# A change to a kernel

A Trainium2 kernel in raw Bass. Each change is traced through the code before it is run; then its result is given, and at the end why.

## The inputs

From the reference program:

~~~python
D_MODEL = 1024
BATCH = 1
SEQ = 256
DEPTH = 1
GRID_W = 64
N_MEM = 256
EPS = 1e-6
ATT_HEADS = 8
ATT_KV_HEADS = 2
ATT_HEAD_DIM = 64
ATT_WIDTH = ATT_HEADS * ATT_HEAD_DIM
KV_WIDTH = ATT_KV_HEADS * ATT_HEAD_DIM
ROPE_THETA = 10000.0
Q_BLOCK = 128
SGU_GROUPS = 4
SGU_WIDTH = 512
SGU_GROUP_CH = SGU_WIDTH // SGU_GROUPS
SGU_CHUNK = 128
IN_COLS = ATT_WIDTH + 2 * KV_WIDTH + 2 * SGU_WIDTH + 2 * D_MODEL
X_HEADS = 4
X_HEAD_DIM = 128
X_WIDTH = X_HEADS * X_HEAD_DIM
N_GROUPS = 4
EXPERTS_PER_GROUP = 4
N_EXPERTS = N_GROUPS * EXPERTS_PER_GROUP
TOP_K = 2
D_EXPERT = 512
DEPTH_2 = 2
N_MIXERS = 2
SB_HEADS = 16
SB_HEAD_DIM = D_MODEL // SB_HEADS
RET_HEADS = 8
RET_QK_DIM = D_MODEL // RET_HEADS
RET_V_DIM = 2 * RET_QK_DIM
RET_CHUNK = 128
ROPE_BASE = 10000.0
N_EXPERTS_2 = 16
EXPERTS_PER_GROUP_2 = N_EXPERTS_2 // N_GROUPS
D_EXPERT_2 = D_MODEL // 2
N_SB = (DEPTH_2 + 1) // 2
N_RET = DEPTH_2 // 2
DEEPNORM_ALPHA = (2 * DEPTH_2) ** 0.25
LN_EPS = 1e-5
def setup_inputs(seed=0):
    out = dict(first_inputs(seed))
    for name, value in second_inputs(seed + 1).items():
        if name != "x":
            out[name + "_2"] = value
    return out
def setup_inputs(seed=0):
    import zlib
    import numpy as np
    out = dict(_drawn_inputs(seed))
    spreads = {}
    factors = {'b_rg': 2.683, 'ret_gn_g_2': 8.0, 'router_b_2': 8.0}
    for name, (base, spread) in spreads.items():
        noise = np.random.default_rng([zlib.crc32(name.encode()), seed]).standard_normal(out[name].shape)
        drawn = base * np.exp(spread * noise) if base else spread * noise
        out[name] = __import__('jax').numpy.asarray(drawn.astype(out[name].dtype))
    for name, factor in factors.items():
        out[name] = (out[name] * factor).astype(out[name].dtype)
    return out
~~~

## The kernel

This version passes the check below. Parts that the changes do not touch are left out, as marked.

~~~python
from contextlib import ExitStack
import concourse.bass as bass
import numpy as np
from concourse import mybir
F32 = mybir.dt.float32
F32R = mybir.dt.float32r
I32 = mybir.dt.int32
U32 = mybir.dt.uint32
ALU = mybir.AluOpType
ACT = mybir.ActivationFunctionType
AX = mybir.AxisListType.X
P = 128
SEQ = 256
NT = SEQ // P
D = 1024
KC = D // P
PAN = 4096
RING = 6
DRING = 3
QUARTERS = 4
CAP = 64
NE = 16
# ... lines 23 to 31 left out
C_ID, C_NEGU, C_NEG1, C_CAUSAL, C_NEGMASK, C_ONES, C_SLOT = [i * P for i in range(7)]
# ... lines 33 to 40 left out
TURN_COLS = P + 32
CST_COLS = C_STRIP + 20
# ... lines 43 to 74 left out
def build(nc, A, out, stop, final_ready):
    ctx = ExitStack()
    def sb(name, shape, dt=F32):
        return ctx.enter_context(nc.sbuf_tensor(name, shape, dt))
    sems = {}
    def S(name):
        if name not in sems:
            sems[name] = ctx.enter_context(nc.semaphore(name))
        return sems[name]
    ring_lo = sb("ring_lo", [P, DRING, PAN])
    with nc.sbuf_tensor("ring_hi", [P, RING - DRING, PAN], F32) as ring_hi:
# ... lines 86 to 97 left out
    with nc.sbuf_tensor("hT", [P, KC, SEQ], F32) as hT:
        pass
    with nc.sbuf_tensor("XTH", [P, KC, SEQ], F32R) as XTH:
        pass
    YLS = sb("YLS", [P, 3, 512], F32R)
    XROWS = sb("XROWS", [P, 512])
    ZR, ZT = 8960, 11264
    with nc.sbuf_tensor("Z", [P, 12288], F32) as Z:
        pass
    with nc.sbuf_tensor("Z_before_SELQ", [P, 2560], F32):
        with nc.sbuf_tensor("SELQ", [P, NT, 4 * CAP], F32R) as SELQ:
            with nc.sbuf_tensor("TURN", [P, NT, TURN_COLS], F32R) as TURNER:
                pass
    ROH, ROL = sb("ROH", [P, KC, SEQ], F32R), sb("ROL", [P, KC, SEQ], F32R)
    sb("Z_low", [P, ZR - 2 * KC * SEQ])
    SELTS = sb("SELTS", [P, 3, SEQ], F32R)
    YHS = sb("YHS", [P, 3, 512], F32R)
    sb("Z_high", [P, 12288 - ZT])
    with nc.sbuf_tensor("XSPLIT", [P, 3, D], F32R) as XSPLIT:
        pass
    DM = sb("DM", [P, 3072])
    AROW = sb("AROW", [P, 2, 256])
    ADT = sb("ADT", [P, 256])
# ... lines 121 to 126 stand in the diff
        pass
    LNG = sb("LNG", [P, 2, D])
    GB = sb("GB", [P, D])
    CST = sb("CST", [P, CST_COLS])
    VT = sb("VT", [P, 2, 96])
    ADA = sb("ADA", [P, 96])
    LNM = sb("LNM", [P, 2, 2, KC])
    FOLD = GQK[:, 9, 32:32 + KC]
    GMOE = sb("GMOE", [P, KC])
# ... lines 136 to 145 left out
    SGB = GB[:, :].rearrange("p (k n) -> p k n", k=2)
    SM = sb("SM", [P, 2, 384])
    CS2 = sb("CS2", [P, 2, SEQ])
    ST = sb("ST", [P, 2, NT, 2, 6])
    MV = sb("MV", [P, 2, NT, 2])
    MS = sb("MS", [P, 2, 20])
    RS = sb("RS", [P, 2, 20])
# ... lines 153 to 160 stand in the diff
    def ada_place(n):
        return (slice(64 * (n % 2), 64 * (n % 2) + 64), slice(0, 256)) if to_moe(n) else (slice(0, P), slice(P * (n % 2), P * (n % 2) + P))
    def cst(at, n=P, rows=slice(0, P)):
        return CST[rows, at:at + n]
    ident = cst(C_ID)
    V_MIX, V_CROSS, V_MEM, V_C, V_GN, V_BS, V_FIN, V_LG, V_LB = 0, 8, 16, 24, 32, 48, 52, 60, 68
# ... lines 167 to 254 left out
    def panel(pe, key, n):
        assert taken[1][progress[1]] == key, key
        progress[1] += 1
        r, landed_at, _ = place[key, 0]
# ... lines 259 to 290 left out
    RT = Z[:, 11264:12288]
    SELX = [zv(2048 + 256 * k, NT, P) for k in range(2)]
    free = [3072 + NT * TURN_COLS]
    def cols(n):
        free[0] += n
        assert free[0] <= ZR
        return Z[:, free[0] - n:free[0]]
    XE = cols(KC * 4 * CAP).rearrange("p (c s) -> p c s", c=KC)
    SG = cols(512)
    YF = [cols(512) for _ in range(2)]
    SGX = cols(512)
    HH = cols(512)
    HT = cols(4 * P).rearrange("p (c s) -> p c s", c=4)
# ... lines 304 to 311 stand in the diff
    RANK = RT[:, 0:32].rearrange("p (t e) -> p t e", t=NT)
    COMB = RT[:, 32:64].rearrange("p (t e) -> p t e", t=NT)
    SELT = RT[:, 64:96].rearrange("p (t e) -> p t e", t=NT)
    RKX = [RT[:, 96 + 8 * k:98 + 8 * k] for k in range(2)]
# ... lines 316 to 325 stand in the diff
            eng.wait_ge(S("moe_" + name), v)
    block = ctx.enter_context(nc.Block())
    NLAYER = sum(1 for k in order if k[0] == "moe")
    MOE_ADA = [(10, 11), (18, 19)]
    @block.tensor
    def _(pe):
        def mm(o, l, r, start, stop):
            return nc.tensor.matmul(o, l, r, start=start, stop=stop, skip_group_check=True)
# ... lines 334 to 411 left out
        def out_project(key, panels, at=0, chunk_ready=None, rows_first=True):
            banks = {(t, h): claim(pe, (key, "o", t, h), "A") for t in range(NT) for h in range(2)}
            def piece(j, q, c0, hi, lo, t):
                first, last = j == 0 and q == 0, j == panels - 1 and q == QUARTERS - 1
# ... lines 416 to 422 left out
            for j in range(panels):
# ... lines 424 to 436 left out
                for q, c0, hi, lo in quarters((key, j), D):
                    if chunk_ready:
                        chunk_ready(at + 4 * j + c0)
                    first, last = j == 0 and q == 0, j == panels - 1 and q == QUARTERS - 1
# ... lines 441 to 520 left out
        for nme, _, w in IN:
# ... lines 522 to 615 left out
        def moe(L):
# ... lines 617 to 619 left out
            acc = []
            def residual_in(t):
                for h in range(2):
                    acc.append(claim(pe, ("y", 0, 2 * t + h), "A"))
                    ins = mm(acc[2 * t + h], ident, X[:, t, 512 * h:512 * h + 512], True, False)
                    if t == 1:
                        ins.then_inc(m(0, ("x_gu", "xdone")[h]), 1)
# ... lines 627 to 646 left out
            else:
                if L == 1:
                    ada_panels_now(16, 17)
                acc = [claim(pe, ("y", L, i), "A") for i in range(4)]
# ... lines 651 to 659 stand in the diff
            mm(o[:, 16:48].rearrange("p (k e) -> p k e", k=2), cst(C_ONES), SELT[:, 0:1, :].broadcast_to([P, 2, 16]), False, False)
            fill(mm(o[:, 32:48], cst(C_ONES), SELT[:, 1, :], False, True), ("rank", L))
            progress[0] += 1
            for b in (B_GU, B_Y, B_XG, B_TR):
                pe.wait_ge(drained[b], uses[b])
            def gather_chunk(bank, c, t, low, start, stop):
                x = (XLR if low else XHR)[t][:, P * c:P * c + P]
                return mm(ps[:, bank, SEQ * (c % 2):SEQ * (c % 2) + SEQ], x, SELQ[:, t, :], start, stop)
# ... lines 668 to 683 left out
            def turn_pair_slots(k):
                bank = (B_XG, B_TR)[k]
# ... lines 686 to 688 left out
            def gather_more(k):
                by4 = src[:, :, :].rearrange("p t (i h j) -> p t h i j", h=2, j=4)
# ... lines 691 to 694 left out
            def turn_more():
                by4 = XROWS[:, :].rearrange("p (i j) -> p j i", j=4)
# ... lines 697 to 714 left out
            def turn_h(bank):
                by4 = HH.rearrange("p (i c) -> p c i", c=4)
# ... lines 717 to 719 left out
            def turn_more_h():
                by4 = HH.rearrange("p (i c) -> p c i", c=4)
# ... lines 722 to 736 left out
            def scatter_half(k, h, last=False):
                for t in range(NT):
                    for y in (YH, YL):
                        ins = mm(acc[2 * t + h], SELT_[k][:, t * P:(t + 1) * P], y[h], False, last and y is YL)
# ... lines 741 to 743 left out
            def scatter_more():
                for t in range(NT):
                    for y in (YH, YL):
                        for h in range(2):
# ... lines 748 to 753 stand in the diff
                at = [[place[("moe", L), PER * a + j][1] for j in range(PER)] for a in range(2)]
                wg, wu = ([slot(s[a][j]).rearrange("p (c n) -> p c n", n=512) for a in range(2)] for j in range(2))
                wd = [slot(s[a][2]).rearrange("p (c n) -> p c n", n=D) for a in range(2)]
                banks = (B_GU, B_Y) if k == 0 else (B_Y, B_GU)
                def chunks_in(c):
                    if c % 2 == 0:
                        wait_moe(pe, L, ("xe_a", "xe_v")[c // 2 % 2], 1 + c // 4)
                def scatter_before(h):
                    wait_moe(pe, L, "ye", 2 * p - 1 + h)
                    wait_moe(pe, L, "swt", p)
                    return scatter_half(1 - k, h)
                if k == 0 and not first:
                    wait_moe(pe, L, "xe_a", 2 * q + 2)
                    wait_moe(pe, L, "xe_v", 2 * q + 2)
                for a in range(2):
# ... lines 769 to 772 left out
                    lo = P * k + CAP * a
                    gate_up(banks[a], lambda c: XE[:, c, lo:lo + CAP], wg[a], wu[a], S("moe_gu"), a == 0,
                            chunks_in if first and a == 0 else None)
                    if first and a == 0 and L:
                        pe.wait_ge(S("diag"), 2 * L)
# ... lines 778 to 783 stand in the diff
                        if L:
                            pe.wait_ge(S("gate_in"), L)
                    turn_pair_slots(0)
                    turn_pair_slots(1)
                    if not first:
                        scatter_before(0)
                elif not final:
                    wait_moe(pe, L, "sel", q + 2)
                    wait_moe(pe, L, "swt", 2 * q + 2)
                    wait_moe(pe, L, "ws", 2 * q + 2)
# ... lines 794 to 803 left out
                down_half(banks[1], 0, wd)
                if k == 1 and not final:
                    wait_moe(pe, L, "xe_a", 2 * q + 3)
                    wait_moe(pe, L, "xe_v", 2 * q + 3)
# ... lines 808 to 818 stand in the diff
                            wait_moe(pe, L, "swt", p + 2)
                            wait_moe(pe, L, "ws", p + 2)
# ... lines 821 to 827 stand in the diff
                        turn_more()
                        pe.wait_ge(m(L, "x_xe"), b1 + j)
                        wait_moe(pe, L, "ye", 2 * p + 2)
                        gate_up(B_GU, lambda c: XEX[:, c, :], wg, wu, m(L, "x_gu"), False)
                        pe.wait_ge(m(L, "x_h"), b1 + j)
                        turn_more_h()
                        pe.wait_ge(m(L, "x_ht"), b1 + j)
                        down_more(wd, m(L, "x_y"))
                        pe.wait_ge(m(L, "x_swt"), b1 + j)
                        pe.wait_ge(m(L, "x_ye"), b1 + j)
                        scatter_more().then_inc(m(L, "xdone"), 1)
# ... lines 839 to 845 stand in the diff
                pair(q, 0)
                pair(q, 1)
            pair(NE // 4 - 1, 0)
            pair(NE // 4 - 1, 1, final=True)
            wait_moe(pe, L, "swt", NE // 2)
            for h in range(2):
                wait_moe(pe, L, "ye", NE - 1 + h)
# ... lines 853 to 970 left out
        if NLAYER > 2:
            moe(2)
        if stop is None:
# ... lines 974 to 988 stand in the diff
                return
            old, k = before
            if old[0] == "moe":
                if k % PER == 0:
                    sp.wait_ge(S("table"), old[1] + 1)
                wait_expert_read(old[1], k // PER, k // PER % 2, k % PER)
            elif old in split_no and place[key, j][0] < DRING:
                for q in range(QUARTERS):
                    if q == QUARTERS - 1 or (old, q) in ON_VECTOR:
                        sp.wait_ge(*low_done(old, q))
            else:
                sp.wait_ge(*freed_by[old])
        def load(r, src, size):
            sp.dma_start(slot(r)[:, 0:size].rearrange("p (c n) -> p c n", n=src.shape[2]), src).then_inc(landed[r], 16)
# ... lines 1003 to 1005 left out
        sp.dma_start(MEM, A["mem"][0].rearrange("(t p) d -> p t d", p=P)).then_inc(S("mem_in"), 16)
        sp.dma_start(CST[:, :], A["cst"]).then_inc(S("cst_in"), 16)
        for r, v in ((V_FIN, A["g_final"]), (V_LG, A["ln_g_2"][0, 1]), (V_LB, A["ln_b_2"][0, 1])):
            sp.dma_start(VROW[r:r + 8, 0, :], v.rearrange("(k p) -> k p", p=P)).then_inc(S("norm_vec_in"), 16)
# ... lines 1010 to 1015 left out
        def gains(i):
            sp.wait_ge(S("x_ready"), i + 1)
            for row, v in enumerate((A["ln_g_2"], A["ln_b_2"])):
                sp.dma_start(LNG[:, row, :], v[i // 2, i % 2].partition_broadcast(P)).then_inc(S("gains_in"), 16)
        for key, src in stream:
            if key == ("ckv", 1):
                sp.dma_start(X[:, :, :], A["x"][0].rearrange("(t p) d -> p t d", p=P)).then_inc(S("x_in"), 16)
# ... lines 1023 to 1051 left out
    def bc(ap, shape, *axes):
        for a in axes:
            ap = ap.unsqueeze(a)
        return ap.broadcast_to([P] + list(shape))
    TURN = {
# ... lines 1057 to 1062 left out
        TURN[tag] = ((lambda s: lambda c: ADA[:, 24 * s + 8 + c:24 * s + 9 + c])(s), (lambda s: lambda c: ADA[:, 24 * s + c:24 * s + c + 1])(s))
    @block.scalar
    def _(act):
        Copy = ACT.Copy
# ... lines 1067 to 1072 left out
        def turn_out(key, chunks, dest):
            scale, shift = TURN.get(key, (None, None))
# ... lines 1075 to 1086 left out
        def split_next(key, between={}, parts=range(QUARTERS)):
# ... lines 1088 to 1091 left out
            r, landed_at, _ = place[key, 0]
# ... lines 1093 to 1102 left out
        def turn_split(key, chunks, at=0, first=0, into=high):
            scale, shift = TURN.get(key, (None, None))
# ... lines 1105 to 1158 left out
        for nme, v, after in (("su", SU, "sv"), ("sv", SV, "ga0")):
# ... lines 1160 to 1167 left out
        for nme, v, h, after in (("ga0", GA, 0, "ga1"), ("ga1", GA, 1, "gb0"), ("gb0", GBT, 0, "gb1"), ("gb1", GBT, 1, None)):
# ... lines 1169 to 1179 left out
        def ada_copy(*ns):
            for n in ns:
                if n >= 4:
                    act.wait_ge(S("ada_turned"), n // 2 - 1)
                rows, cols = ada_place(n)
# ... lines 1185 to 1189 left out
        def attention(tag, heads, scale, fillers, split=None, blocks={}):
# ... lines 1191 to 1238 left out
        def moe(L):
# ... lines 1240 to 1258 left out
            gain, shift = (GMOE[:, :], None) if L == 0 else (ADA[:, 24 * (2 * L - 1) + 8:24 * (2 * L - 1) + 16], ADA[:, 24 * (2 * L - 1):24 * (2 * L - 1) + 8])
# ... lines 1260 to 1268 left out
            def swt_out(k, done):
                o = ps[:, (B_XG, B_TR)[k], 0:NT * TURN_COLS].rearrange("p (t j) -> p t j", t=NT)[:, :, 0:P]
                nc.scalar.activation(SELT_[k].rearrange("p (t s) -> p t s", t=NT), o, Copy).then_inc(done, 1)
            def swt_more_out(done):
                nc.scalar.activation(SELT_[2], ps[:, B_TR, 0:SEQ], Copy)
                nc.scalar.activation(WSLOT[2], ps[:, B_TR, SEQ:SEQ + 1], Copy).then_inc(done, 1)
            def silu(p, k, a):
                wait_moe(act, L, "gu", 2 * p + a + 1)
                wait_moe(act, L, "h", 2 * p + a - 1)
                bank = (B_GU, B_Y)[(k + a) % 2]
                r = slice(CAP * a, CAP * a + CAP)
                nc.scalar.activation(SG[r, :], ps[CAP - CAP * a:P - CAP * a, bank, :], ACT.Silu).then_inc(S("moe_sg"), 1)
            def yh_out(p, k, h):
                if L:
                    wait_moe(act, L - 1, "yf", 2 * p + h + 1)
                else:
                    wait_moe(act, L, "y", 2 * p + h + 1)
                    wait_moe(act, L, "ws", p + 1)
                wait_moe(act, L, "scat", p)
                if L:
                    nc.scalar.activation(YH[h], YF[h], Copy).then_inc(S("moe_yh"), 1)
                else:
                    nc.scalar.activation(YH[h], ps[:, (B_Y, B_GU)[(k + h) % 2], :], Copy, scale=WSLOT[k]).then_inc(S("moe_yh"), 1)
            def pair(q, k, first=False, final=False):
                p = 2 * q + k
                silu(p, k, 0)
                if first and L:
                    act.wait_ge(S("gate_sum"), L)
# ... lines 1297 to 1302 stand in the diff
                elif not final:
                    quad_out(q + 1, 0, (B_XG, B_TR))
                wait_moe(act, L, "htp", p + 1)
                nc.scalar.activation(HT.rearrange("p c s -> p (c s)"), ps[:, (B_GU, B_Y)[k], :], Copy).then_inc(S("moe_ht"), 1)
# ... lines 1307 to 1309 left out
                    swt_out(1, S("moe_swt"))
                elif not final:
                    quad_out(q + 1, 1, (B_XG, B_TR))
# ... lines 1313 to 1323 stand in the diff
                        nc.scalar.activation(XROWS[:, :], ps[:, B_XG, :], Copy).then_inc(m(L, "x_xs"), 1)
                        act.wait_ge(m(L, "x_swp"), b1 + j)
                        act.wait_ge(m(L, "xdone"), b1 + j)
                        swt_more_out(m(L, "x_swt"))
                        act.wait_ge(m(L, "x_gu"), b1 + j + 1)
                        nc.scalar.activation(SGX[CAP:P, :], ps[0:CAP, B_GU, :], ACT.Silu).then_inc(m(L, "x_sg"), 1)
                        act.wait_ge(m(L, "x_htp"), b1 + j)
                        nc.scalar.activation(HTX.rearrange("p c s -> p (c s)"), ps[:, B_GU, 0:SEQ], Copy).then_inc(m(L, "x_ht"), 1)
                        act.wait_ge(m(L, "x_yf" if L else "x_y"), b1 + j)
                        act.wait_ge(m(L, "x_swt"), b1 + j)
                        if L:
                            nc.scalar.activation(YH[2], SGX, Copy).then_inc(m(L, "x_yh"), 1)
                        else:
# ... lines 1337 to 1343 stand in the diff
                pair(q, 0)
                pair(q, 1)
            pair(NE // 4 - 1, 0)
            pair(NE // 4 - 1, 1, final=True)
# ... lines 1348 to 1377 left out
            split_next(("sb", 4), {0: lambda: exps(0), 2: lambda: exps(1)})
# ... lines 1379 to 1457 left out
    def _(dve):
        V = nc.vector
        chain = [0]
        def link(ins):
            chain[0] += 1
            ins.then_inc(S("dve"), 1)
            dve.wait_ge(S("dve"), chain[0])
# ... lines 1465 to 1507 left out
        def turn_out(key, chunks, dest):
            scale, shift = TURN.get(key, (None, None))
# ... lines 1510 to 1521 left out
        def turn_split(key, chunks, at=0, first=0, into=(high, low)):
            scale, shift = TURN.get(key, (None, None))
# ... lines 1524 to 1573 left out
        drain(V.tensor_copy(WST[:, :, :].rearrange("p g q -> p (g q)"), o), ("ws", 0))
# ... lines 1575 to 1583 left out
        link(V.scalar_tensor_tensor(out=RR, in0=KK, scalar=-6.28125, in1=bc(ANG, [2, SEQ], 1), op0=ALU.mult, op1=ALU.add))
        link(V.scalar_tensor_tensor(out=RR, in0=KK, scalar=-(2 * np.pi - 6.28125), in1=RR, op0=ALU.mult, op1=ALU.add))
# ... lines 1586 to 1597 left out
        def ada_end(n):
            if n % 6:
# ... lines 1600 to 1605 left out
                gain = VT[:, 0, V_FIN:V_FIN + 8] if s == 0 else VT[:, 0, V_LG:V_LG + 8] if s == 2 else LNM[:, s // 2, 0, :]
                bias = VT[:, 0, V_LB:V_LB + 8] if s == 2 else LNM[:, s // 2, 1, :]
                if s:
                    dve.wait_ge(S("fold_in"), 16 * 4)
                    shift = ADA[:, 24 * s:24 * s + 8]
# ... lines 1611 to 1751 left out
        def moe(L):
# ... lines 1753 to 1788 left out
            if L == 0:
                ex = RT[:, 128:136].rearrange("p (t e) -> p t e", t=NT)
                V.tensor_tensor(ex, lg[:, :, 0:4], g8[:, :, 0:1].broadcast_to([P, NT, 4]), ALU.subtract).then_inc(S("group_logits"), 1)
# ... lines 1792 to 1811 left out
            link(V.tensor_tensor(w2, w1, RT[:, 224:226], ALU.mult))
            V.tensor_tensor(o1, o1, w1.unsqueeze(2).broadcast_to([P, NT, 16]), ALU.mult)
            link(V.tensor_tensor(o2, o2, w2.unsqueeze(2).broadcast_to([P, NT, 16]), ALU.mult))
            link(V.tensor_tensor(COMB, o1, o2, ALU.add))
            dve.wait_ge(S("chosen"), L + 1)
# ... lines 1817 to 1822 stand in the diff
            if L == 0:
                gain, shift = GMOE[:, :], None
            else:
                s = 24 * (2 * L - 1)
                gain, shift = ADA[:, s + 8:s + 16], ADA[:, s:s + 8]
# ... lines 1828 to 1833 stand in the diff
                                ALU.subtract).then_inc(m(L, "x_rk"), 1)
                dve.wait_ge(m(L, "x_rk"), made)
                for t in range(NT):
                    ins = V.tensor_scalar(SELX[a][:, t, :], slots, RKX[a][:, t:t + 1], None, ALU.is_equal)
                ins.then_inc(m(L, "x_sel"), 1)
            def quad_out(q, part, banks):
                wait_moe(dve, L, "xg", 2 * q + part + 1)
                bank = banks[(2 * part + 1) % len(banks)]
# ... lines 1842 to 1848 left out
            def weights_out(p, k):
                wait_moe(dve, L, "swt", p + 1)
# ... lines 1851 to 1865 left out
            def hidden(p, k, a):
                wait_moe(dve, L, "sg", 2 * p + a + 1)
                wait_moe(dve, L, "htp", p)
                bank = (B_GU, B_Y)[(k + a) % 2]
                r = slice(CAP * a, CAP * a + CAP)
                V.tensor_tensor(HH[r, :], ps[r, bank, :], SG[r, :], ALU.mult).then_inc(S("moe_h"), 1)
            def y_out(p, k, h):
                o = ps[:, (B_Y, B_GU)[(k + h) % 2], :]
                if L:
                    wait_moe(dve, L, "y", 2 * p + h + 1)
                    wait_moe(dve, L, "ws", p + 1)
# ... lines 1877 to 1881 left out
                if L:
                    V.tensor_tensor(YL[h], YF[h], YH[h].bitcast(F32), ALU.subtract).then_inc(S("moe_ye"), 1)
                else:
                    V.scalar_tensor_tensor(out=YL[h], in0=o, scalar=WSLOT[k], in1=YH[h].bitcast(F32),
                                           op0=ALU.mult, op1=ALU.subtract).then_inc(S("moe_ye"), 1)
# ... lines 1887 to 1897 stand in the diff
                    if not final:
# ... lines 1899 to 1918 stand in the diff
                        V.tensor_tensor(HH[CAP:P, :], ps[CAP:P, B_GU, :], SGX[CAP:P, :], ALU.mult).then_inc(m(L, "x_h"), 1)
                        if L:
                            dve.wait_ge(m(L, "x_y"), b1 + j)
                            dve.wait_ge(m(L, "x_swt"), b1 + j)
                            for h in range(2):
                                r = slice(CAP * h, CAP * h + CAP)
                                ins = V.scalar_tensor_tensor(out=SGX[r, :], in0=ps[r, B_Y, :], scalar=WSLOT[2][r, :], in1=GB[r, 512 * h:512 * h + 512],
                                                             op0=ALU.mult, op1=ALU.mult)
                            ins.then_inc(m(L, "x_yf"), 1)
                        dve.wait_ge(m(L, "x_yh"), b1 + j)
                        dve.wait_ge(m(L, "xdone"), b1 + j)
                        if L:
                            V.tensor_tensor(YL[2], SGX, YH[2].bitcast(F32), ALU.subtract).then_inc(m(L, "x_ye"), 1)
# ... lines 1932 to 1938 stand in the diff
            link(V.tensor_copy(weights_high, COMB))
            V.tensor_tensor(TURNER[:, :, P + 16:P + 32], COMB, weights_high.bitcast(F32), ALU.subtract).then_inc(S("turner_in"), 1)
            dve.wait_ge(S("rows_high"), NT * L + 2)
            V.tensor_tensor(XLR[1].rearrange("p (c i) -> p c i", c=KC), XN[:, 1, :].rearrange("p (i c) -> p c i", c=KC),
# ... lines 1943 to 1959 stand in the diff
                ada_end(16)
            for part in range(2):
                quad_out(0, part, FIRST_BANKS)
            if L:
                diag(2 * L - 1)
            pair(0, 0, first=True)
# ... lines 1966 to 1996 left out
        def moe_norm(L):
            def bank(t, h):
# ... lines 1999 to 2032 left out
        if ("sb", 0) in order:
# ... lines 2034 to 2045 left out
                V.tensor_tensor(d, d, bc(cst(C_CAUSAL), [2, P], 1), ALU.mult).then_inc(S("sp"), 1)
# ... lines 2047 to 2056 left out
            for n in (12, 13):
                o = result(dve, ("ada", n))
                rows, cols = ada_place(n)
# ... lines 2060 to 2128 left out
    def _(pool):
# ... lines 2130 to 2209 left out
def kernel(**inputs):
# ... lines 2211 to 2215 left out
    for name, a in given:
        arrays[f"in_{name}"] = a
        A[name] = nc.dram_tensor(f"in_{name}", a.shape, mybir.dt.from_np(a.dtype), kind="ExternalInput").ap()
# ... lines 2219 to 2222 left out
~~~

## The check

Each version is built for the chip and then run in the instruction-level simulator with its race detector on. The run must end, and the outputs must be finite and agree with the reference within bounds. A version can fail by a data race, a semaphore race, a deadlock, NaN or inf, wrong values, a read of memory that it has not written, or a refusal by the build. The simulator fills memory that was never written with NaN and refuses most reads of bytes that still belong to an earlier tile. The race detector takes semaphore waits and drains, with what follows from them, as order. Queue order serves between TensorE's matmuls and transposes, except in the row-tile case below; on another engine it does not order a compute instruction's write after an earlier compute instruction's read, whatever the distance. It also counts as data races, when nothing orders them, two engines on one PSUM bank and 32-partition quadrant, reads included; two matmuls from different row tiles of one tiling mode into one bank and quadrant; and two Pool instructions in which different Q7 cores both read or both write the same 16 partitions, the cores being counted from each operand's start partition. A wait on an engine's compute instruction covers its earlier compute instructions. Most reads of SBUF or PSUM bytes last written under another tensor's name are refused, padding included.

## Change 1, to the kernel above

~~~diff
--- before.py
+++ after.py
@@ -121,6 +121,8 @@
     sb("AROW_spare", [P, 256])
     with nc.sbuf_tensor("XSPLIT_last", [P, D], F32R) as XSPLIT_last:
         pass
+    with nc.sbuf_tensor("SELF", [P, 2, NT, P], F32R) as SELF:
+        pass
     WST = sb("WST", [P, 4, P])
     GQK = sb("GQK", [P, 10, 64])
     with nc.sbuf_tensor("XTL", [P, KC, SEQ], F32R) as XTL:
@@ -153,8 +155,8 @@
     NEGH = sb("NEGH", [P, 20])
     SX = sb("SX", [P, 2, 3, NT])
     RTI = GQK[:, 9, 0:32].bitcast(U32).rearrange("p (i t e) -> p i t e", i=2, t=NT)
-    TBL = sb("TBL", [1, 3, 3, NE], I32)
-    TBF = SM[0:1, 0, 0:8 * NE].rearrange("p (b e) -> p b e", e=NE)
+    TBL = sb("TBL", [65, 6, NE], I32)
+    TBF = SM[0:1, 0, 0:16 * NE].rearrange("p (b e) -> p b e", e=NE)
     ps = ctx.enter_context(nc.psum_tensor("ps", [P, 8, 512], F32))
     def to_moe(n):
         return n // 6 % 2 == 1 and n % 6 < 4
@@ -304,8 +306,16 @@
     HTX = cols(4 * CAP).rearrange("p (c s) -> p c s", c=4)
     WSLOT = [cols(1) for _ in range(3)]
     WTOKX = [cols(NT) for _ in range(2)]
+    RANKF = cols(32).rearrange("p (t e) -> p t e", t=NT)
+    WTURN = cols(32)
+    WHALF, HALF = cols(2), cols(2)
     SELT_ = [SELTS[:, a, :] for a in range(3)]
     XEX = RT[:, 512:1024].rearrange("p (c s) -> p c s", s=CAP)
+    STRIP = 32
+    XEF = RT[:, 512:768].rearrange("p (c s) -> p c s", s=STRIP)
+    YFF = RT[:, 512:1024]
+    SGF = [SGX[CAP:P, 256 * a:256 * a + 256] for a in range(2)]
+    HTF = HTX.rearrange("p c s -> p (c s)")[:, 0:4 * STRIP].rearrange("p (c s) -> p c s", c=4)
     XHR, XLR = [XSPLIT[:, 0, :], XSPLIT[:, 1, :]], [XSPLIT[:, 2, :], XSPLIT_last[:, :]]
     YH, YL = [YHS[:, a, :] for a in range(3)], [YLS[:, a, :] for a in range(3)]
     STRIPS = RT[:, 512:512 + SEQ]
@@ -316,10 +326,10 @@
     B_XG, B_TR, B_GU, B_Y = 4, 5, 6, 7
     FIRST_BANKS = (B_GU, B_Y, B_XG, B_TR)
     def m(L, name):
-        return S(f"m{L}_{name}")
+        return S(name)
     PER_LAYER = {"gu": NE, "sg": NE, "h": NE, "htp": NE // 2, "ht": NE // 2, "y": NE, "yf": NE, "yh": NE, "ye": NE,
                  "scat": NE // 2 - 1, "swp": NE // 2, "swt": NE // 2, "ws": NE // 2, "sel": NE // 4, "xg": NE // 2,
-                 "xe_a": NE // 2, "xe_v": NE // 2}
+                 "xe_a": NE // 2, "xe_v": NE // 2, "self": NE}
     def wait_moe(eng, L, name, v):
         v = v + L * PER_LAYER[name]
         if not isinstance(v, int) or v > 0:
@@ -651,9 +661,7 @@
                 pe.wait_ge(S("acc_zero"), L)
                 n = 4 if L == 1 else 8
                 for i in range(n):
-                    ins = mm(acc[i % 4], YH[0][:, 0:P], YH[0], True, False)
-                    if i >= n - 2:
-                        ins.then_inc(m(L, ("x_gu", "xdone")[i - n + 2]), 1)
+                    mm(acc[i % 4], YH[0][:, 0:P], YH[0], True, False)
             pe.wait_ge(S("chosen"), L + 1)
             o = claim(pe, ("rank", L), "B")
             mm(o[:, 0:32], cst(C_CAUSAL), SELT.rearrange("p t e -> p (t e)"), True, False)
@@ -748,6 +756,58 @@
                             r = slice(CAP * h, CAP * (h + 1))
                             ins = mm(acc[2 * t + h], SELT_[2][r, t * P:(t + 1) * P], y[2][r, :], False, False)
                 return ins
+            def early(p, k, a, wg, wu, first):
+                e = 2 * p + a
+                fits = pe.value_load(TBL[32 * L:32 * L + 1, 3, bass.ds(e, 1)], min_val=0, max_val=1)
+                c1 = pe.value_load(TBL[32 * L:32 * L + 1, 4, bass.ds(e, 1)], min_val=1, max_val=48)
+                bank = (B_XG, B_TR)[a]
+                with pe.If(fits > 0):
+                    if k == 1:
+                        wait_moe(pe, L, "swt", p + 1)
+                        wait_moe(pe, L, "ws", p + 1)
+                    if first and L:
+                        pe.wait_ge(S("gate_in"), L)
+                    wait_moe(pe, L, "self", e + 1)
+                    for c in range(KC):
+                        for t in range(NT):
+                            for x in (XHR, XLR):
+                                ins = mm(ps[:, bank, STRIP * c:STRIP * c + STRIP], x[t][:, P * c:P * c + P], SELF[:, a, t, 0:STRIP],
+                                         t == 0 and x is XHR, t == NT - 1 and x is XLR)
+                    ins.then_inc(S("f_xg"), 1)
+                    pe.wait_ge(S("f_xe"), c1)
+                    for c in range(KC):
+                        for r, w in enumerate((wg, wg, wu, wu)):
+                            ins = mm(ps[STRIP * r:STRIP * r + STRIP, bank, 0:256], XEF[:, c, :], w[:, c, 256 * (r % 2):256 * (r % 2) + 256], c == 0, c == KC - 1)
+                    ins.then_inc(S("f_gu"), 1)
+            def late(p, k, a, wd, final):
+                e = 2 * p + a
+                fits = pe.value_load(TBL[32 * L:32 * L + 1, 3, bass.ds(e, 1)], min_val=0, max_val=1)
+                c1 = pe.value_load(TBL[32 * L:32 * L + 1, 4, bass.ds(e, 1)], min_val=1, max_val=48)
+                bank = (B_XG, B_TR)[a]
+                with pe.If(fits > 0):
+                    if k == 0:
+                        wait_moe(pe, L, "swt", p + 2)
+                        wait_moe(pe, L, "ws", p + 2)
+                    elif not final:
+                        wait_moe(pe, L, "xe_a", p + 2)
+                        wait_moe(pe, L, "xe_v", p + 2)
+                    for t in range(NT):
+                        mm(ps[:, bank, P + P * t:2 * P + P * t], SELF[:, a, t, :], TURNER[:, t, 0:P], True, True)
+                    by4 = SGF[a].rearrange("p (i c) -> p c i", c=4)
+                    for c in range(4):
+                        for r in range(2):
+                            mm(ps[CAP * r:CAP * r + CAP, bank, STRIP * c:STRIP * c + STRIP], by4[:, c, :],
+                               CST[CAP:P, C_ID + CAP + STRIP * r:C_ID + CAP + STRIP * r + STRIP], True, True)
+                    for t in range(NT):
+                        ins = mm(ps[:, bank, 3 * P:3 * P + 32], SELF[:, a, t, :], TURNER[:, t, P:P + 32], t == 0, t == NT - 1)
+                    ins.then_inc(S("f_tp"), 1)
+                    pe.wait_ge(S("f_ht"), c1)
+                    for c in range(4):
+                        for r in range(4):
+                            ins = mm(ps[STRIP * r:STRIP * r + STRIP, bank, 0:256], HTF[:, c, :], wd[:, c, 256 * r:256 * r + 256], c == 0, c == 3)
+                    ins.then_inc(S("f_y"), 1)
+                    pe.wait_ge(S("f_ye"), c1)
+                    scatter_more()
             def pair(q, k, first=False, final=False):
                 p = 2 * q + k
                 s = [[place[("moe", L), PER * a + j][0] for j in range(PER)] for a in range(2)]
@@ -778,6 +838,11 @@
                         for h in range(2):
                             ins = mm(ps[:, (B_XG, B_TR)[h], :], cst(C_ONES), GB[:, h * 512:(h + 1) * 512], True, True)
                         ins.then_inc(S("gate_sum"), 1)
+                if first:
+                    pe.wait_ge(S("table"), L + 1)
+                for a in range(2):
+                    early(p, k, a, wg[a], wu[a], first)
+                pe.wait_ge(S("f_h"), pe.value_load(TBL[32 * L:32 * L + 1, 5, bass.ds(2 * p + 1, 1)], min_val=1, max_val=48))
                 if k == 0:
                     if first:
                         pe.wait_ge(S("turner_in"), 2 * L + 2)
@@ -808,11 +873,13 @@
                     gather_quad(1)
                 down_half(banks[0], 1, wd)
                 for a in range(2):
+                    late(p, k, a, wd[a], final)
+                for a in range(2):
                     more(p, k, a, wg[a], wu[a], wd[a], final)
             def more(p, k, a, wg, wu, wd, final):
                 e = 2 * p + a
-                nb = pe.value_load(TBL[0:1, L, 0, bass.ds(e, 1)], min_val=0, max_val=3)
-                b1 = pe.value_load(TBL[0:1, L, 1, bass.ds(e, 1)], min_val=1, max_val=48)
+                nb = pe.value_load(TBL[32 * L:32 * L + 1, 0, bass.ds(e, 1)], min_val=0, max_val=3)
+                b1 = pe.value_load(TBL[32 * L:32 * L + 1, 1, bass.ds(e, 1)], min_val=1, max_val=48)
                 with pe.If(nb > 0):
                     with pe.Fori(0, nb) as j:
                         if k == 0:
@@ -821,7 +888,7 @@
                         elif not final:
                             wait_moe(pe, L, "xe_a", p + 2)
                             wait_moe(pe, L, "xe_v", p + 2)
-                        pe.wait_ge(m(L, "x_sel"), b1 + 2 * p + 1 + j)
+                        pe.wait_ge(m(L, "x_sel"), b1 + j)
                         gather_more(a)
                         turn_more_slots(a, m(L, "x_swp"))
                         pe.wait_ge(m(L, "x_xs"), b1 + j)
@@ -839,7 +906,6 @@
             pe.wait_ge(S("rows_high"), NT * (L + 1))
             wait_moe(pe, L, "sel", 1)
             gather_first()
-            pe.wait_ge(S("table"), L + 1)
             pair(0, 0, first=True)
             pair(0, 1)
             with pe.Fori(1, NE // 4 - 1) as q:
@@ -974,15 +1040,17 @@
             assert progress == [len(taken[0]), len(taken[1])]
     @block.sync
     def _(sp):
-        blocks_done = [None, None]
+        blocks_done, fits_done = [None, None], [None, None]
         def wait_expert_read(L, e, a, j):
             if j == 0:
-                blocks_done[a] = sp.value_load(TBL[0:1, L, 2, bass.ds(e, 1)], min_val=1, max_val=48)
+                blocks_done[a] = sp.value_load(TBL[32 * L:32 * L + 1, 2, bass.ds(e, 1)], min_val=1, max_val=48)
+                fits_done[a] = sp.value_load(TBL[32 * L:32 * L + 1, 5, bass.ds(e, 1)], min_val=1, max_val=48)
             if j < 2:
                 wait_moe(sp, L, "gu", e + 1)
             else:
                 wait_moe(sp, L, "y", e + 2 - a)
             sp.wait_ge(m(L, "x_gu" if j < 2 else "xdone"), blocks_done[a])
+            sp.wait_ge(S("f_gu" if j < 2 else "f_y"), fits_done[a])
         def wait_slot(key, j):
             before = place[key, j][2]
             if before is None:
@@ -1297,6 +1365,10 @@
                     nc.scalar.activation(GB[:, 0:512], ps[:, B_XG, :], Copy)
                     nc.scalar.activation(GB[:, 512:1024], ps[:, B_TR, :], Copy).then_inc(S("gate_in"), 1)
                 silu(p, k, 1)
+                if first:
+                    act.wait_ge(S("table"), L + 1)
+                for a in range(2):
+                    early(p, a)
                 if k == 0:
                     wait_moe(act, L, "swp", p + 1)
                     swt_out(0, S("moe_swt"))
@@ -1313,11 +1385,38 @@
                 for h in range(2):
                     yh_out(p, k, h)
                 for a in range(2):
+                    late(p, a)
+                for a in range(2):
                     more(p, a)
+            def early(p, a):
+                e = 2 * p + a
+                fits = act.value_load(TBL[32 * L:32 * L + 1, 3, bass.ds(e, 1)], min_val=0, max_val=1)
+                c1 = act.value_load(TBL[32 * L:32 * L + 1, 4, bass.ds(e, 1)], min_val=1, max_val=48)
+                with act.If(fits > 0):
+                    act.wait_ge(S("f_gu"), c1 + 1)
+                    nc.scalar.activation(SGF[a], ps[0:CAP, (B_XG, B_TR)[a], 0:256], ACT.Silu).then_inc(S("f_sg"), 1)
+            def late(p, a):
+                e = 2 * p + a
+                fits = act.value_load(TBL[32 * L:32 * L + 1, 3, bass.ds(e, 1)], min_val=0, max_val=1)
+                c1 = act.value_load(TBL[32 * L:32 * L + 1, 4, bass.ds(e, 1)], min_val=1, max_val=48)
+                bank = (B_XG, B_TR)[a]
+                with act.If(fits > 0):
+                    act.wait_ge(S("f_tp"), c1)
+                    nc.scalar.activation(HTF.rearrange("p c s -> p (c s)"), ps[:, bank, 0:P], Copy)
+                    nc.scalar.activation(SELT_[2], ps[:, bank, P:3 * P], Copy)
+                    nc.scalar.activation(WTURN, ps[:, bank, 3 * P:3 * P + 32], Copy).then_inc(S("f_ht"), 1)
+                    act.wait_ge(S("f_yf"), c1)
+                    if L:
+                        nc.scalar.activation(YH[2], YFF, Copy).then_inc(S("f_yh"), 1)
+                    else:
+                        act.wait_ge(S("f_y"), c1 + 1)
+                        for r in range(2):
+                            ins = nc.scalar.activation(YH[2][:, 256 * r:256 * r + 256], ps[:, bank, 0:256], Copy, scale=WHALF[:, r:r + 1])
+                        ins.then_inc(S("f_yh"), 1)
             def more(p, a):
                 e = 2 * p + a
-                nb = act.value_load(TBL[0:1, L, 0, bass.ds(e, 1)], min_val=0, max_val=3)
-                b1 = act.value_load(TBL[0:1, L, 1, bass.ds(e, 1)], min_val=1, max_val=48)
+                nb = act.value_load(TBL[32 * L:32 * L + 1, 0, bass.ds(e, 1)], min_val=0, max_val=3)
+                b1 = act.value_load(TBL[32 * L:32 * L + 1, 1, bass.ds(e, 1)], min_val=1, max_val=48)
                 with act.If(nb > 0):
                     with act.Fori(0, nb) as j:
                         act.wait_ge(m(L, "x_xr"), b1 + j)
@@ -1337,7 +1436,6 @@
                             nc.scalar.activation(YH[2], ps[:, B_Y, :], Copy, scale=WSLOT[2]).then_inc(m(L, "x_yh"), 1)
             for part in range(2):
                 quad_out(0, part, FIRST_BANKS)
-            act.wait_ge(S("table"), L + 1)
             pair(0, 0, first=True)
             pair(0, 1)
             with act.Fori(1, NE // 4 - 1) as q:
@@ -1817,6 +1915,7 @@
             o = result(dve, ("rank", L))
             V.tensor_copy(TBF[0:1, 0, :], o[0:1, 32:48])
             link(V.scalar_tensor_tensor(out=RANK, in0=o[:, 0:32].rearrange("p (t e) -> p t e", t=NT), scalar=1.0, in1=SELT, op0=ALU.add, op1=ALU.mult))
+            V.tensor_scalar(RANKF, RANK, -1.0 - CAP, None, ALU.add)
             drain(V.tensor_scalar(RANK, RANK, -1.0, None, ALU.add), ("rank", L))
             read(dve, ("rank", L))
             slots = cst(C_SLOT)
@@ -1828,6 +1927,52 @@
             def choose_quad(q):
                 V.tensor_tensor(SELQ.rearrange("p t (e s) -> p t e s", e=4), bc(slots[:, 0:CAP], [NT, 4, CAP], 1, 1),
                                 RANK[:, :, bass.ds(4 * q, 4)].unsqueeze(3).broadcast_to([P, NT, 4, CAP]), ALU.is_equal).then_inc(S("moe_sel"), 1)
+            def choose_fits(e, a):
+                V.tensor_tensor(SELF[:, a].rearrange("p t (k s) -> p t k s", s=STRIP), bc(slots[:, 0:STRIP], [NT, P // STRIP, STRIP], 1, 1),
+                                RANKF[:, :, bass.ds(e, 1)].unsqueeze(3).broadcast_to([P, NT, P // STRIP, STRIP]), ALU.is_equal).then_inc(S("moe_self"), 1)
+            def early(a, fits, c1):
+                bank = (B_XG, B_TR)[a]
+                with dve.If(fits > 0):
+                    dve.wait_ge(S("f_xg"), c1)
+                    for c in range(KC):
+                        o = ps[:, bank, STRIP * c:STRIP * c + STRIP]
+                        if shift is None:
+                            ins = V.tensor_scalar(XEF[:, c, :], o, gain[:, c:c + 1], None, ALU.mult)
+                        else:
+                            ins = V.tensor_scalar(XEF[:, c, :], o, gain[:, c:c + 1], shift[:, c:c + 1], ALU.mult, ALU.add)
+                    ins.then_inc(S("f_xe"), 1)
+                    dve.wait_ge(S("f_sg"), c1)
+                    V.tensor_tensor(SGF[a], ps[CAP:P, bank, 0:256], SGF[a], ALU.mult).then_inc(S("f_h"), 1)
+            def late(e, a, fits, c1):
+                bank = (B_XG, B_TR)[a]
+                with dve.If(fits > 0):
+                    dve.wait_ge(S("f_ht"), c1)
+                    w = WTURN.rearrange("p (y e) -> p y e", y=2)[:, :, bass.ds(e, 1)]
+                    V.tensor_reduce(WSLOT[2], w, mybir.AxisListType.XY, ALU.add).then_inc(S("f_w"), 1)
+                    dve.wait_ge(S("f_w"), c1)
+                    ins = V.tensor_scalar(WHALF, HALF, WSLOT[2], None, ALU.mult)
+                    if L:
+                        ins.then_inc(S("f_wh"), 1)
+                        dve.wait_ge(S("f_wh"), c1)
+                        dve.wait_ge(S("f_y"), c1 + 1)
+                        for h in range(2):
+                            for r in range(2):
+                                v = slice(CAP * h, CAP * h + CAP)
+                                ins = V.scalar_tensor_tensor(out=YFF[v, 256 * r:256 * r + 256], in0=ps[v, bank, 0:256], scalar=WHALF[v, r:r + 1],
+                                                             in1=GB[v, 512 * h + 256 * r:512 * h + 256 * r + 256], op0=ALU.mult, op1=ALU.mult)
+                        ins.then_inc(S("f_yf"), 1)
+                    else:
+                        ins.then_inc(S("f_yf"), 1)
+                        ins = V.tensor_copy(TBF[0:1, 13, 0:1], TBF[0:1, 6, 0:1]).then_inc(S("f_wh"), 1)
+                    dve.wait_ge(S("f_yh"), c1)
+                    if L:
+                        V.tensor_tensor(YL[2], YFF, YH[2].bitcast(F32), ALU.subtract).then_inc(S("f_ye"), 1)
+                    else:
+                        for r in range(2):
+                            v = slice(256 * r, 256 * r + 256)
+                            ins = V.scalar_tensor_tensor(out=YL[2][:, v], in0=ps[:, bank, 0:256], scalar=WHALF[:, r:r + 1], in1=YH[2][:, v].bitcast(F32),
+                                                         op0=ALU.mult, op1=ALU.subtract)
+                        ins.then_inc(S("f_ye"), 1)
             def choose_more(e, a, j, made):
                 V.tensor_copy(WTOKX[a].unsqueeze(2), COMB[:, :, bass.ds(e, 1)])
                 V.tensor_tensor(RKX[a].unsqueeze(2), RANK[:, :, bass.ds(e, 1)], CST[:, bass.ds(C_OFF + j, 1)].unsqueeze(1).broadcast_to([P, NT, 1]),
@@ -1887,11 +2032,16 @@
             def pair(q, k, first=False, final=False):
                 p = 2 * q + k
                 e = 2 * p
-                load = [[dve.value_load(TBL[0:1, L, i, bass.ds(e + a, 1)], min_val=i, max_val=(3, 48)[i]) for i in range(2)] for a in range(2)]
-                hidden(p, k, 0)
-                if first and L:
-                    dve.wait_ge(S("gate_in"), L)
+                if first:
+                    hidden(p, k, 0)
+                    if L:
+                        dve.wait_ge(S("gate_in"), L)
+                load = [[dve.value_load(TBL[32 * L:32 * L + 1, i, bass.ds(e + a, 1)], min_val=i % 3, max_val=(3, 48, 0, 1, 48)[i]) for i in (0, 1, 3, 4)] for a in range(2)]
+                if not first:
+                    hidden(p, k, 0)
                 hidden(p, k, 1)
+                for a in range(2):
+                    early(a, *load[a][2:])
                 if k == 0:
                     weights_out(p, 0)
                     weights_out(p + 1, 1)
@@ -1899,20 +2049,24 @@
                         choose_next(q)
                 elif not final:
                     quad_out(q + 1, 0, (B_XG, B_TR))
-                for a in range(2):
-                    choose_more(e + a, a, 0, load[0][1] + (e + a))
                 if k == 1 and not final:
                     quad_out(q + 1, 1, (B_XG, B_TR))
                 for h in range(2):
                     y_out(p, k, h)
                 for a in range(2):
-                    more(e + a, a, *load[a])
+                    late(e + a, a, *load[a][2:])
+                for a in range(2):
+                    more(e + a, a, *load[a][:2])
+                if not final:
+                    for a in range(2):
+                        choose_fits(e + 2 + a, a)
             def choose_next(q):
                 if not isinstance(q, int) or q < NE // 4 - 1:
                     choose_quad(q + 1)
             def more(e, a, nb, b1):
                 with dve.If(nb > 0):
                     with dve.Fori(0, nb) as j:
+                        choose_more(e, a, j, b1 + j)
                         dve.wait_ge(m(L, "x_xg"), b1 + j)
                         xe_out(m(L, "x_xe"))
                         dve.wait_ge(m(L, "x_sg"), b1 + j)
@@ -1932,7 +2086,6 @@
                         else:
                             V.scalar_tensor_tensor(out=YL[2], in0=ps[:, B_Y, :], scalar=WSLOT[2], in1=YH[2].bitcast(F32),
                                                    op0=ALU.mult, op1=ALU.subtract).then_inc(m(L, "x_ye"), 1)
-                        choose_more(e, a, j + 1, b1 + e + j + (2 - a))
             dve.wait_ge(m(L, "xdone"), 1)
             choose_quad(0)
             weights_high = TURNER[:, :, P:P + 16]
@@ -1943,17 +2096,35 @@
                             XHR[1].bitcast(F32).rearrange("p (c i) -> p c i", c=KC), ALU.subtract).then_inc(S("row_1_low"), 1)
             for n in ((6, 8), (16,), ())[L]:
                 ada_add(n)
-            for b in range(1, 4):
-                ins = V.tensor_scalar(TBF[0:1, b, :], TBF[0:1, 0, :], b * CAP + 0.5, None, ALU.is_gt)
+            for a in range(2):
+                choose_fits(a, a)
+            if L == 0:
+                V.tensor_reduce(HALF, ident.rearrange("p (h r i) -> p r h i", h=2, r=2), mybir.AxisListType.XY, ALU.add)
+                for name in ("f_gu", "f_y", "f_h"):
+                    V.memset(TBF[0:1, 14, 0:1], 0.0).then_inc(S(name), 1)
+            for b, over in enumerate((CAP, CAP + STRIP, 2 * CAP, 3 * CAP)):
+                ins = V.tensor_scalar(TBF[0:1, 1 + b, :], TBF[0:1, 0, :], over + 0.5, None, ALU.is_gt)
             link(ins)
-            link(V.tensor_tensor(TBF[0:1, 4, :], TBF[0:1, 1, :], TBF[0:1, 2, :], ALU.add))
-            link(V.tensor_tensor(TBF[0:1, 4, :], TBF[0:1, 4, :], TBF[0:1, 3, :], ALU.add))
-            link(V.memset(TBF[0:1, 6, :], 1.0))
-            link(V.tensor_tensor_scan(TBF[0:1, 5, :], TBF[0:1, 6, :], TBF[0:1, 4, :], 1.0, ALU.mult, ALU.add))
-            link(V.tensor_tensor(TBF[0:1, 7, :], TBF[0:1, 5, :], TBF[0:1, 4, :], ALU.subtract))
-            V.tensor_copy(TBL[0:1, L, 0, :], TBF[0:1, 4, :])
-            V.tensor_copy(TBL[0:1, L, 1, :], TBF[0:1, 7, :])
-            V.tensor_copy(TBL[0:1, L, 2, :], TBF[0:1, 5, :]).then_inc(S("table"), 1)
+            V.tensor_tensor(TBF[0:1, 5, :], TBF[0:1, 1, :], TBF[0:1, 2, :], ALU.subtract)
+            V.memset(TBF[0:1, 6, :], 1.0)
+            V.memset(TBF[0:1, 12, :], 1.0)
+            link(V.tensor_tensor(TBF[0:1, 7, :], TBF[0:1, 2, :], TBF[0:1, 3, :], ALU.add))
+            link(V.tensor_tensor(TBF[0:1, 7, :], TBF[0:1, 7, :], TBF[0:1, 4, :], ALU.add))
+            V.tensor_copy(TBF[0:1, 10, :], TBF[0:1, 5, :])
+            ins = V.tensor_copy(TBF[0:1, 11, :], TBF[0:1, 7, :])
+            if L:
+                link(V.tensor_copy(TBF[0:1, 12, 0:2], TBL[32 * L - 32:32 * L - 31, 2:6:3, NE - 1]))
+                V.scalar_tensor_tensor(out=TBF[0:1, 11, 0:1], in0=TBF[0:1, 12, 0:1], scalar=-1.0, in1=TBF[0:1, 7, 0:1], op0=ALU.add, op1=ALU.add)
+                ins = V.scalar_tensor_tensor(out=TBF[0:1, 10, 0:1], in0=TBF[0:1, 12, 1:2], scalar=-1.0, in1=TBF[0:1, 5, 0:1], op0=ALU.add, op1=ALU.add)
+            link(ins)
+            V.tensor_tensor_scan(TBF[0:1, 8, :], TBF[0:1, 6, :], TBF[0:1, 11, :], 1.0, ALU.mult, ALU.add)
+            link(V.tensor_tensor_scan(TBF[0:1, 9, :], TBF[0:1, 6, :], TBF[0:1, 10, :], 1.0, ALU.mult, ALU.add))
+            V.tensor_copy(TBL[32 * L:32 * L + 1, 2, :], TBF[0:1, 8, :])
+            V.tensor_copy(TBL[32 * L:32 * L + 1, 5, :], TBF[0:1, 9, :])
+            V.tensor_copy(TBL[32 * L:32 * L + 1, 0, :], TBF[0:1, 7, :])
+            V.tensor_copy(TBL[32 * L:32 * L + 1, 3, :], TBF[0:1, 5, :])
+            V.tensor_tensor(TBL[32 * L:32 * L + 1, 1, :], TBF[0:1, 8, :], TBF[0:1, 7, :], ALU.subtract)
+            V.tensor_tensor(TBL[32 * L:32 * L + 1, 4, :], TBF[0:1, 9, :], TBF[0:1, 5, :], ALU.subtract).then_inc(S("table"), 1)
             dve.wait_ge(S("table"), L + 1)
             ada_end((8, 14, 22)[L])
             if L == 1:
~~~

### Trace

1. Hunks in order.
- `SELF` [P,2,NT,P], F32R, 512 columns, laid where `WST` [P,4,P] follows.
- `TBL` becomes [65,6,NE], one row per layer at partitions 0, 32 and 64; `TBF` grows from 8 to 16 rows of `SM`.
- New Z columns: `RANKF`, `WTURN`, `WHALF`, `HALF`. Views: `XEF`/`YFF` in RT 512.., `SGF` in `SGX`, `HTF` in `HTX`.
- `m` drops the layer from semaphore names; `self` is counted per layer.
- Zero matmuls lose their `x_gu`/`xdone` increments.
- PE gains `early` and `late` on banks 4 and 5, an `f_h` wait, new `TBL` indices and a simpler `x_sel` wait.
- SP waits also on `f_gu`/`f_y`.
- ACT gains `early` and `late`; its table wait moves.
- DVE: `RANKF` computed beside `RANK`; `choose_fits`, `early`, `late`; table loads move; `choose_more` moves into the loop; table arithmetic rewritten.

2. Space. `free` starts at 3072 + 2·160 = 3392. XE 2048 gives 5440, SG 5952, YF 6976, SGX 7488, HH 8000, HT 8512, HTX 8768, WSLOT 8771, WTOKX 8775. The new 32 + 32 + 2 + 2 reach 8843, below ZR = 8960. `SELF` is 2·2·128 = 512 columns, exactly the 4·128 of `WST`, so no other tensor is covered. `TBL` grows from 144 to 96 elements per partition, which is in fact a shrink. `TBF` 256 columns fit in `SM`'s 384.

3. Table. Counts are compared with 64.5, 96.5, 128.5 and 192.5. Row 5 = row1 − row2, so fits is 1 for counts 65..96. Row 7 = row2 + row3 + row4: count 100 gives 1, count 200 gives 3. Row 8 scans from 1.0. Rows 1 to 4 are covered by `link(ins)`, and rows 5, 6 and 12 by the link on row 7. For L > 0, `TBL[..., 2:6:3, NE - 1]` picks rows 2 and 5, and `-1` plus the scan's start of 1.0 carries the previous total. The copies of rows 10 and 11 precede the link on row 12, so rewriting element 0 is ordered. Output partitions 32 and 64 differ from input partition 0, but every two-input instruction has both inputs at 0, so the two-quadrant hazard of the Trainium skill's VectorE page does not arise. Closed.

4. Do shared semaphore names break counts? `x_gu` and `xdone` start at 1 from `residual_in`. With b1 = 1 + earlier blocks, block j leaves `x_gu` at b1 + j + 1, the value ACT awaits. The next layer continues from the carried total, so the removed increments are not needed. `dve.wait_ge(m(L, "xdone"), 1)` is already met at L = 1, but `result(dve, ("rank", L))` precedes it and waits on PE matmuls issued after the zero matmuls, which complete in order. Closed.

5. `f_gu`, `f_y` and `f_h` get 1 from DVE memsets. The first PE increment of `f_gu` follows `f_xe`, itself a later DVE instruction, and all PE reads of these counts follow `table`. For a first fit c1 = 1: `f_gu` goes to 2 and ACT waits c1 + 1 = 2. The value in `TBL` row 5 for expert 2p+1 equals 1 + fits so far, matching `f_h`. Three memsets write `TBF[0:1, 14, 0:1]` without a read; whether the detector objects to write after write is not stated.

6. Rank lines, in issue order. `link(V.scalar_tensor_tensor(out=RANK, ...))` writes RANK and DVE waits for it. Then `V.tensor_scalar(RANKF, RANK, -1.0 - CAP, None, ALU.add)` reads RANK[:, 2, 16], with no increment and no link. Then `drain(V.tensor_scalar(RANK, RANK, -1.0, None, ALU.add), ("rank", L))` writes the same 32 columns in place. Is anything between them? The inner `V.tensor_scalar` is evaluated as an argument, so it is issued before the helper `drain` can attach anything to it. The earlier link covers only the RANK producer, not the new read. The check says that queue order on an engine other than TensorE does not order a write after an earlier read, whatever the distance. This pair has no semaphore wait and no drain instruction between its members. Before the change the in-place instruction was the only reader, and its own read and write belong together. The pair is therefore an unordered write after read, at L = 0, on every input.

7. `RANKF` contents: selected tokens of rank 64..95 give 0..31, unselected ones −65. `choose_fits` reads it after later links, so read after write is ordered. `SELF` holds four copies of 32 slots, so `SELT_[2]` gets the selection in each quadrant. PE reads it after `self`. Closed.

8. Early path. `ps[32r:...]` outputs are four column tiles in different quadrants, each started at c = 0. Gate is on 0..63, up on 64..127. ACT's Silu reads 0..63 and writes `SGX[64:128]`; DVE waits `f_sg` before multiplying. PE waits `f_h` before reusing banks 4 and 5. Before `early`, `chunks_in`, `pair`'s own `xe_a`/`xe_v` waits (with `gate_in` in the first pair for L > 0) or the `swt`/`ws` waits free the banks. `XEF` for a = 1 is written after `f_xg`, which follows a = 0's matmuls on the in-order PE. Closed.

9. Late path. The transposes have K = 64 at row 64 and column tiles at 0 and 64, one row tile. Element (64r+i, 32c+s) is hidden 256r + 4i + c = 4(64r+i) + c, which fits the by-4 layout. Up to `f_tp`, every True start finds earlier groups complete, and the last group's two matmuls are adjacent. `WHALF` written again for a = 1: `f_ye` of a = 0 releases PE, then `f_tp`, ACT's `f_ht`, then DVE. That chain orders it, in contrast to step 6.

10. For k == 1 the bank wait is `xe_a >= p + 2` = 2q + 3, while part 1 of the next quad is 2q + 4. `more` has the same figure for the same experts, so counts of 65..96 met this wait before as well; whether the inputs have such an expert there cannot be read off. `HALF` is written only at L = 0 and used later; lines using Z between layers are left out, so its survival is undecided.

11. Weighing. Step 6 is certain on every schedule and comes in the first expert layer, before the pairs run. The possible faults of step 10 depend on load or on hidden lines, and come later. The build has no printed objection. The forecast is a data race on RANK between the new RANKF read and the in-place update.

Verdict before the run: it fails with a data race (chance of passing: 13 in 100).

### Result

The version failed with a data race.

~~~text
RaceCondition: Single-core race (core 0)
WRITE(SELF) without proper synchronization with prior op READ(XSPLIT_last) which is PE instruction #1374, but this WRITE is only synchronized with PE instructions through #1349.
Prior Instruction I-1734 :  PE Matmult wait:S[row_1_low]>=1 out=[dt.float32@ps_set+3072:[[4096, 128], [1, 256]]] in=[dt.float32r@SELQ_set+256:[[512, 128], [1, 256]], dt.float32r@XSPLIT_last_set:[[1024, 128], [1, 128]]] start_tensor_calc=False stop_tensor_calc=True tile_size=(128, 128) tile_position=(0, 0) 
Current Instruction I-22005 : DVE TensorTensor wait:S[dve]>=109 out=[dt.float32r@SELF_set:[[512, 128], [1, 256]]] in=[dt.float32@CST_set+768:[[1082, 128], [0, 2], [0, 4], [1, 32]], dt.float32@Z_set+8775:[[12288, 128], [16, 2], [0, 4], [0, 32]]] op=AluOpType.is_equal  update:S[moe_self]++1
~~~

## Trying a fix

The message sets a DVE write of `SELF` (`choose_fits`, waiting for `dve` 109) against PE matmul #1374, which reads `XSPLIT_last`; DVE is synchronized with PE only through #1349. The `with` block of `XSPLIT_last` closes before `SELF` is placed, so both start where `WST` starts. `XSPLIT_last` spans 1024 columns, `WST` plus 512 of `GQK`; `SELF` takes its first 512. That is `XLR[1]`, the low part of row tile 1, which gathers read for every quad. Step 2 compared `SELF` only with `WST`. A wait would still leave the data overwritten, so `SELF` needs bytes of its own. `AROW_spare` has 256 columns and no printed use. Two copies of the 32 slots fit there instead of four, and `late` can fill each 64-partition half of its bank with its own matmul. The `RANK` pair of step 6 comes earlier on DVE and was not reported.

~~~diff
--- before.py
+++ after.py
@@ -119,8 +119,6 @@
     AROW = sb("AROW", [P, 2, 256])
     ADT = sb("ADT", [P, 256])
-    sb("AROW_spare", [P, 256])
+    SELF = sb("SELF", [P, 2, NT, CAP], F32R)
     with nc.sbuf_tensor("XSPLIT_last", [P, D], F32R) as XSPLIT_last:
-        pass
-    with nc.sbuf_tensor("SELF", [P, 2, NT, P], F32R) as SELF:
         pass
     WST = sb("WST", [P, 4, P])
@@ -793,5 +791,6 @@
                         wait_moe(pe, L, "xe_v", p + 2)
                     for t in range(NT):
-                        mm(ps[:, bank, P + P * t:2 * P + P * t], SELF[:, a, t, :], TURNER[:, t, 0:P], True, True)
+                        for r in range(2):
+                            mm(ps[CAP * r:CAP * r + CAP, bank, P + P * t:2 * P + P * t], SELF[:, a, t, :].bitcast(F32), TURNER[:, t, 0:P].bitcast(F32), True, True)
                     by4 = SGF[a].rearrange("p (i c) -> p c i", c=4)
                     for c in range(4):
@@ -799,6 +798,7 @@
                             mm(ps[CAP * r:CAP * r + CAP, bank, STRIP * c:STRIP * c + STRIP], by4[:, c, :],
                                CST[CAP:P, C_ID + CAP + STRIP * r:C_ID + CAP + STRIP * r + STRIP], True, True)
-                    for t in range(NT):
-                        ins = mm(ps[:, bank, 3 * P:3 * P + 32], SELF[:, a, t, :], TURNER[:, t, P:P + 32], t == 0, t == NT - 1)
+                    for r in range(2):
+                        for t in range(NT):
+                            ins = mm(ps[CAP * r:CAP * r + CAP, bank, 3 * P:3 * P + 32], SELF[:, a, t, :].bitcast(F32), TURNER[:, t, P:P + 32].bitcast(F32), t == 0, t == NT - 1)
                     ins.then_inc(S("f_tp"), 1)
                     pe.wait_ge(S("f_ht"), c1)
@@ -1929,6 +1929,6 @@
                                 RANK[:, :, bass.ds(4 * q, 4)].unsqueeze(3).broadcast_to([P, NT, 4, CAP]), ALU.is_equal).then_inc(S("moe_sel"), 1)
             def choose_fits(e, a):
-                V.tensor_tensor(SELF[:, a].rearrange("p t (k s) -> p t k s", s=STRIP), bc(slots[:, 0:STRIP], [NT, P // STRIP, STRIP], 1, 1),
-                                RANKF[:, :, bass.ds(e, 1)].unsqueeze(3).broadcast_to([P, NT, P // STRIP, STRIP]), ALU.is_equal).then_inc(S("moe_self"), 1)
+                V.tensor_tensor(SELF[:, a].rearrange("p t (k s) -> p t k s", s=STRIP), bc(slots[:, 0:STRIP], [NT, CAP // STRIP, STRIP], 1, 1),
+                                RANKF[:, :, bass.ds(e, 1)].unsqueeze(3).broadcast_to([P, NT, CAP // STRIP, STRIP]), ALU.is_equal).then_inc(S("moe_self"), 1)
             def early(a, fits, c1):
                 bank = (B_XG, B_TR)[a]
~~~

`SELF` is now 2·2·64 = 256 columns, exactly those of `AROW_spare`, so no address moves and `XLR[1]` stays whole. Both halves of the bank get the same 32 slots twice, as four copies gave. The 64-column tiles run in float32 through bitcasts, which keeps 0, 1 and the turned values. New risks are a refused bitcast or tile. Older ones weigh more: `HALF` written only at layer 0, and the bank waits of step 10. Chance of passing: 60 in 100.

The patched version failed with a data race.

~~~text
RaceCondition: Single-core race (core 0)
WRITE(SM) without proper synchronization with prior op WRITE(SM) which is DVE instruction #307, but this WRITE is only synchronized with DVE instructions through #303.
Prior Instruction I-22152 : DVE Memset out=[dt.float32@SM_set+224:[[768, 1], [1, 1]]] mode=Const constant=0  update:S[f_gu]++1
Current Instruction I-22153 : DVE Memset out=[dt.float32@SM_set+224:[[768, 1], [1, 1]]] mode=Const constant=0  update:S[f_y]++1
~~~

### A second try, on top of the first

The first fault is gone: no message names `SELF` or `XSPLIT_last`, and the run reaches the next DVE lines. One that it hid now shows. At layer 0 a loop over `f_gu`, `f_y` and `f_h` issues three memsets to `TBF[0:1, 14, 0:1]`. Row 14 of 16 elements is offset 224 of `SM`, the message's address. The `f_y` memset follows the `f_gu` memset, DVE #307, while DVE is ordered only through #303. Step 5 left this pair open. The memsets only carry increments, so each needs its own element. Two printed slips are mended as well. Step 10's wait on banks 4 and 5 stops at part 0 of the next quad, 2q + 3, while `gather_quad(1)` ends with 2q + 4. `HALF` is written only at layer 0, in Z columns that left-out lines likely reuse.

~~~diff
--- before.py
+++ after.py
@@ -788,6 +788,6 @@
                         wait_moe(pe, L, "ws", p + 2)
                     elif not final:
-                        wait_moe(pe, L, "xe_a", p + 2)
-                        wait_moe(pe, L, "xe_v", p + 2)
+                        wait_moe(pe, L, "xe_a", p + 3)
+                        wait_moe(pe, L, "xe_v", p + 3)
                     for t in range(NT):
                         for r in range(2):
@@ -887,6 +887,6 @@
                             wait_moe(pe, L, "ws", p + 2)
                         elif not final:
-                            wait_moe(pe, L, "xe_a", p + 2)
-                            wait_moe(pe, L, "xe_v", p + 2)
+                            wait_moe(pe, L, "xe_a", p + 3)
+                            wait_moe(pe, L, "xe_v", p + 3)
                         pe.wait_ge(m(L, "x_sel"), b1 + j)
                         gather_more(a)
@@ -2099,8 +2099,8 @@
             for a in range(2):
                 choose_fits(a, a)
+            V.tensor_reduce(HALF, ident.rearrange("p (h r i) -> p r h i", h=2, r=2), mybir.AxisListType.XY, ALU.add)
             if L == 0:
-                V.tensor_reduce(HALF, ident.rearrange("p (h r i) -> p r h i", h=2, r=2), mybir.AxisListType.XY, ALU.add)
-                for name in ("f_gu", "f_y", "f_h"):
-                    V.memset(TBF[0:1, 14, 0:1], 0.0).then_inc(S(name), 1)
+                for i, name in enumerate(("f_gu", "f_y", "f_h")):
+                    V.memset(TBF[0:1, 14, i:i + 1], 0.0).then_inc(S(name), 1)
             for b, over in enumerate((CAP, CAP + STRIP, 2 * CAP, 3 * CAP)):
                 ins = V.tensor_scalar(TBF[0:1, 1 + b, :], TBF[0:1, 0, :], over + 0.5, None, ALU.is_gt)
~~~

The three memsets touch elements 224, 225 and 226 of `SM`, so no write meets another. The longer bank wait cannot deadlock: ACT and DVE both issue part 1 of the next quad before `late`, and 2q + 4 is at most 8, the layer's total. `HALF` rewritten per layer is ordered before its readers by `table`. What stays open is the first run of `early` and `late`: their column tiles, bitcasts and orders in left-out lines. Chance of passing: 62 in 100.

The patched version passed the check.

The run confirms that the build accepts the 64-column tiles and bitcasts, and on the check's inputs no race is reported; the patched version was not run on a chip. It cures both faults. It gives up two of the four slot copies and float32r in those products, and through `p + 3` PE also waits for part 1 of the next quad. The `HALF` move rests on left-out lines. "so each needs its own element" is too strict: a wait by DVE on each memset's own increment before the next memset would order them as well.

## Why change 1 failed

Two rules decide the case. From the code: a tensor opened after a closed `with` block takes the address of the closed one, and both names then stand for the same bytes. From the check: a write by one engine must be ordered after another engine's earlier read of the bytes it overwrites. Before the change `XLR[1]` had no second writer while the gathers read it. Waits alone would not cure this, since later gathers, and `early` itself, still read `XLR[1]` beside `SELF`.

The second fault has its rule from the second message: on DVE, queue order does not order a write after an earlier write of the same element. Before the change no such memsets stood there. All three write 0.0, and no printed line reads the element, so by the printed code the order of these writes cannot change a value; separate elements only satisfy the check here.

A chip would be harmed by the first fault too (not run): by the code, the first half of token tile 1's low parts is overwritten with selection values, and the Trainium skill's overview calls unsynchronised access to the same memory a real hazard.

The trace in hindsight. The outcome was reached by a wrong cause. Step 6 decided it: "The pair is therefore an unordered write after read, at L = 0, on every input". The patched version keeps both RANK lines and passes; the printed lines do not show why the checker accepts them.

Step 2 is false: "so no other tensor is covered". `SELF`'s 512 columns lie on the first 512 of `XSPLIT_last`'s 1024. Step 7's "Closed" missed the same overlap, and so did step 8's, although `early` multiplies `XLR[1]` by `SELF`. Step 11 repeats step 6.

Step 5 rightly left the three memsets open: the second run failed on them. Step 10's `HALF` and `xe_a` figure are both altered in the patched version.

To carry over. When a new tensor is opened after a `with nc.sbuf_tensor(...): pass` block, compute the bytes it covers and compare them with every tensor still in use, released ones included, not only with the tensor that follows it.
